# Prompt attention loop: new order of probability transposes, value matmuls and PSUM evacuations on the tensor and scalar engines

A Trainium2 kernel in raw Bass, reviewed for correctness before it was run.

## The reference

~~~python
import functools
import jax, jax.numpy as jnp
from jax import lax
import numpy as np
D_MODEL = 1024
BATCH = 1
SEQ = 512
DEPTH = 2
DEC_BATCH = 8
DEC_SEQ = 4
PAST_LEN = 2048
PAGE_SIZE = 128
HEAD_DIM = 64
N_HEADS_A = 6
D_A = N_HEADS_A * HEAD_DIM
D_B = 384
N_BLOCKS_B = 6
BLOCK_B = D_B // N_BLOCKS_B
N_HEADS_C = 4
DK_C = 64
DV_C = 64
D_C = N_HEADS_C * DV_C
D_MIX = D_A + D_B + D_C
DILATED_CONFIGS = ((128, 1), (512, 4), (2048, 16))
MAX_WINDOW = 2048
LOCAL_BLK = 128
CONV_W = 4
LRU_C = 8.0
MLSTM_CHUNK = 128
D_FF = 2816
D_PLE = 256
EPS = 1e-6
NEG = -1e30
SPLIT_SIZES = (D_A, D_A, D_A, D_B, D_B, D_C, D_C, D_C, D_C, N_HEADS_C, N_HEADS_C)
SPLIT_IDX = tuple(int(s) for s in np.cumsum(SPLIT_SIZES)[:-1])
N_IN = int(sum(SPLIT_SIZES))
kernel_name = "hybrid_dilated_rglru_mlstm_step"
def _rms(x, g):
    xf = x.astype(jnp.float32)
    y = xf * lax.rsqrt(jnp.mean(jnp.square(xf), axis=-1, keepdims=True) + EPS)
    return (y * g.astype(jnp.float32)).astype(x.dtype)
def _swiglu(x, wg, wu, wd):
    return (jax.nn.silu(x @ wg) * (x @ wu)) @ wd
def _dilated_prompt(q, k, v, window, dil):
    B, S, H, Dh = q.shape
    L = S // dil
    nb = -(-L // LOCAL_BLK)
    Lp = nb * LOCAL_BLK
    n_back = window // dil
    def to_blocks(t):
        t = t.reshape(B, L, dil, H, Dh)
        t = jnp.pad(t, ((0, 0), (0, Lp - L), (0, 0), (0, 0), (0, 0)))
        return t.reshape(B, nb, LOCAL_BLK, dil, H, Dh)
    def with_prev(t):
        prev = jnp.pad(t, ((0, 0), (1, 0), (0, 0), (0, 0), (0, 0), (0, 0)))[:, :nb]
        return jnp.concatenate([prev, t], axis=2)
    qb = to_blocks(q)
    kb = with_prev(to_blocks(k))
    vb = with_prev(to_blocks(v))
    s = jnp.einsum('bnqrhd,bnkrhd->bnrhqk', qb, kb).astype(jnp.float32) * (Dh ** -0.5)
    qi = jnp.arange(LOCAL_BLK)[:, None]
    ki = jnp.arange(2 * LOCAL_BLK)[None, :]
    dist = LOCAL_BLK + qi - ki
    band = (dist >= 0) & (dist <= n_back)
    not_first = jnp.arange(nb)[:, None, None] > 0
    valid = band[None] & (not_first | (ki >= LOCAL_BLK)[None])
    valid = valid[None, :, None, None]
    s = jnp.where(valid, s, NEG)
    m = jnp.max(s, axis=-1)
    p = jnp.where(valid, jnp.exp(s - m[..., None]), 0.0)
    den = jnp.sum(p, axis=-1)
    num = jnp.einsum('bnrhqk,bnkrhd->bnqrhd', p, vb.astype(jnp.float32))
    num = num.reshape(B, Lp, dil, H, Dh)[:, :L].reshape(B, S, H, Dh)
    def stat(t):
        return jnp.transpose(t, (0, 1, 4, 2, 3)).reshape(B, Lp, dil, H)[:, :L].reshape(B, S, H)
    return num, stat(m), stat(den)
def _dilated_sample(q, kc, vc, window, dil):
    B, T, H, Dh = q.shape
    W = kc.shape[1] - T
    n = window // dil + 1
    idx = W + jnp.arange(T)[:, None] - dil * jnp.arange(n)[None, :]
    valid = (idx >= 0)[None, :, None, :]
    flat = jnp.maximum(idx, 0).reshape(-1)
    kg = jnp.take(kc, flat, axis=1).reshape(B, T, n, H, Dh)
    vg = jnp.take(vc, flat, axis=1).reshape(B, T, n, H, Dh)
    s = jnp.einsum('bthd,btnhd->bthn', q, kg).astype(jnp.float32) * (Dh ** -0.5)
    s = jnp.where(valid, s, NEG)
    m = jnp.max(s, axis=-1)
    p = jnp.where(valid, jnp.exp(s - m[..., None]), 0.0)
    den = jnp.sum(p, axis=-1)
    num = jnp.einsum('bthn,btnhd->bthd', p, vg.astype(jnp.float32))
    return num, m, den
def _combine(parts):
    M = functools.reduce(jnp.maximum, [m for _, m, _ in parts])
    num = sum(nm * jnp.exp(m - M)[..., None] for nm, m, _ in parts)
    den = sum(d * jnp.exp(m - M) for _, m, d in parts)
    return num / den[..., None]
def _lin_op(left, right):
    a1, b1 = left
    a2, b2 = right
    return a1 * a2, a2 * b1 + b2
def _rglru(xb, conv_buf, h0, w):
    B, T, _ = xb.shape
    xp = jnp.concatenate([conv_buf.astype(xb.dtype), xb], axis=1)
    xc = w['conv_b'] + sum(xp[:, j:j + T] * w['conv_w'][j] for j in range(CONV_W))
    new_buf = xp[:, T:]
    xr = xc.reshape(B, T, N_BLOCKS_B, BLOCK_B)
    r = jax.nn.sigmoid(jnp.einsum('btnc,ncd->btnd', xr, w['w_rg_a']).reshape(B, T, D_B) + w['b_rg_a'])
    i = jax.nn.sigmoid(jnp.einsum('btnc,ncd->btnd', xr, w['w_rg_x']).reshape(B, T, D_B) + w['b_rg_x'])
    log_a = -LRU_C * r.astype(jnp.float32) * jax.nn.softplus(-w['lru_lambda'].astype(jnp.float32))
    a = jnp.exp(log_a)
    b = jnp.sqrt(-jnp.expm1(2.0 * log_a)) * (i * xc).astype(jnp.float32)
    b = b.at[:, 0].add(a[:, 0] * h0.astype(jnp.float32))
    _, h = lax.associative_scan(_lin_op, (a, b), axis=1)
    return h, h[:, -1], new_buf
def _mlstm_chunk(carry, inp):
    C, n, m = carry
    q, k, v, ig, lf = inp
    L = q.shape[1]
    b = jnp.cumsum(lf, axis=1)
    Dm = b[:, :, None, :] - b[:, None, :, :] + ig[:, None, :, :]
    causal = jnp.tril(jnp.ones((L, L), dtype=bool))[None, :, :, None]
    Dm = jnp.where(causal, Dm, NEG)
    inter = b + m[:, None, :]
    mt = jnp.maximum(inter, jnp.max(Dm, axis=2))
    Wt = jnp.exp(Dm - mt[:, :, None, :])
    wi = jnp.exp(inter - mt)
    A = Wt * jnp.einsum('bthd,bshd->btsh', q, k)
    num = jnp.einsum('btsh,bshd->bthd', A, v) + wi[..., None] * jnp.einsum('bthk,bhkv->bthv', q, C)
    den = jnp.sum(A, axis=2) + wi * jnp.einsum('bthk,bhk->bth', q, n)
    h = num / jnp.maximum(jnp.abs(den), jnp.exp(-mt))[..., None]
    m_new = mt[:, -1]
    ws = jnp.exp(b[:, -1:] - b + ig - m_new[:, None])
    wc = jnp.exp(b[:, -1] + m - m_new)
    C_new = wc[..., None, None] * C + jnp.einsum('bsh,bshk,bshv->bhkv', ws, k, v)
    n_new = wc[..., None] * n + jnp.einsum('bsh,bshk->bhk', ws, k)
    return (C_new, n_new, m_new), h
def _mlstm(q, k, v, ig, lf, C0, n0, m0):
    B, T = q.shape[:2]
    chunk = MLSTM_CHUNK if T % MLSTM_CHUNK == 0 else T
    nc = T // chunk
    def split(t):
        t = t.astype(jnp.float32)
        return jnp.moveaxis(t.reshape((B, nc, chunk) + t.shape[2:]), 1, 0)
    xs = (split(q), split(k), split(v), split(ig), split(lf))
    (C, n, m), h = lax.scan(_mlstm_chunk, (C0, n0, m0), xs)
    h = jnp.moveaxis(h, 0, 1).reshape(B, T, N_HEADS_C, DV_C)
    return h, C, n, m
def _token_mixing(u, w, cache):
    B, T, _ = u.shape
    z = u @ w['w_in']
    qa, ka, va, xb, gb, qc, kc, vc, oc, ic, fc = jnp.split(z, SPLIT_IDX, axis=-1)
    qa = qa.reshape(B, T, N_HEADS_A, HEAD_DIM)
    ka = ka.reshape(B, T, N_HEADS_A, HEAD_DIM)
    va = va.reshape(B, T, N_HEADS_A, HEAD_DIM)
    if cache is None:
        parts = [_dilated_prompt(qa, ka, va, wd, dl) for wd, dl in DILATED_CONFIGS]
        keep = min(MAX_WINDOW, T)
        new_k, new_v = ka[:, T - keep:], va[:, T - keep:]
        conv_buf = jnp.zeros((B, CONV_W - 1, D_B), u.dtype)
        h0 = jnp.zeros((B, D_B), jnp.float32)
        C0 = jnp.zeros((B, N_HEADS_C, DK_C, DV_C), jnp.float32)
        n0 = jnp.zeros((B, N_HEADS_C, DK_C), jnp.float32)
        m0 = jnp.zeros((B, N_HEADS_C), jnp.float32)
    else:
        k_cache, v_cache, conv_buf, h0, C0, n0, m0 = cache
        kcat = jnp.concatenate([k_cache.astype(ka.dtype), ka], axis=1)
        vcat = jnp.concatenate([v_cache.astype(va.dtype), va], axis=1)
        parts = [_dilated_sample(qa, kcat, vcat, wd, dl) for wd, dl in DILATED_CONFIGS]
        new_k, new_v = ka, va
    ya = _rms(_combine(parts).reshape(B, T, D_A).astype(u.dtype), w['g_out_a'])
    hb, hT, new_buf = _rglru(xb, conv_buf, h0, w)
    yb = _rms(jax.nn.gelu(gb) * hb.astype(u.dtype), w['g_out_b'])
    qc = qc.reshape(B, T, N_HEADS_C, DK_C)
    kc = kc.reshape(B, T, N_HEADS_C, DK_C) * (DK_C ** -0.5)
    vc = vc.reshape(B, T, N_HEADS_C, DV_C)
    igc = ic.astype(jnp.float32) + w['b_mlstm_i'].astype(jnp.float32)
    lfc = jax.nn.log_sigmoid(fc.astype(jnp.float32) + w['b_mlstm_f'].astype(jnp.float32))
    hc, C1, n1, m1 = _mlstm(qc, kc, vc, igc, lfc, C0.astype(jnp.float32),
                            n0.astype(jnp.float32), m0.astype(jnp.float32))
    hc = jax.nn.sigmoid(oc).reshape(B, T, N_HEADS_C, DV_C) * hc.astype(u.dtype)
    yc = _rms(hc, w['g_out_c'].reshape(N_HEADS_C, DV_C)).reshape(B, T, D_C)
    y = jnp.concatenate([ya, yb, yc], axis=-1) @ w['w_out']
    return y, (new_k, new_v, new_buf, hT, C1, n1, m1)
def _layer(x, pe, w, cache):
    f1 = _swiglu(_rms(x, w['g_f1_pre']), w['w_f1_gate'], w['w_f1_up'], w['w_f1_down'])
    x = x + 0.5 * _rms(f1, w['g_f1_post'])
    ymix, st = _token_mixing(_rms(x, w['g_mix_pre']), w, cache)
    x = x + _rms(ymix, w['g_mix_post'])
    f2 = _swiglu(_rms(x, w['g_f2_pre']), w['w_f2_gate'], w['w_f2_up'], w['w_f2_down'])
    x = x + 0.5 * _rms(f2, w['g_f2_post'])
    gate = jax.nn.sigmoid(_rms(x, w['g_ple_pre']) @ w['w_ple_gate'])
    x = x + _rms(gate * (pe.astype(x.dtype) @ w['w_ple_proj']), w['g_ple_post'])
    return x, st
def setup_inputs(seed: int = 0) -> dict:
    key = jax.random.key(seed)
    keys = iter(jax.random.split(key, 64))
    f32 = jnp.float32
    def nrm(shape, scale):
        return jax.random.normal(next(keys), shape, f32) * scale
    def gain(shape):
        return 1.0 + nrm(shape, 0.02)
    W_BUF = min(MAX_WINDOW, PAST_LEN)
    u = jax.random.uniform(next(keys), (DEPTH, D_B), f32, minval=0.9, maxval=0.999)
    s = u ** (1.0 / LRU_C)
    lam = jnp.log(s) - jnp.log1p(-s)
    return {
        'x_prompt': nrm((BATCH, SEQ, D_MODEL), 1.0),
        'x_sample': nrm((DEC_BATCH, DEC_SEQ, D_MODEL), 1.0),
        'cache_k': nrm((DEPTH, DEC_BATCH, W_BUF, N_HEADS_A, HEAD_DIM), 1.0),
        'cache_v': nrm((DEPTH, DEC_BATCH, W_BUF, N_HEADS_A, HEAD_DIM), 1.0),
        'state_conv': nrm((DEPTH, DEC_BATCH, CONV_W - 1, D_B), 1.0),
        'state_h': nrm((DEPTH, DEC_BATCH, D_B), 0.5),
        'state_C': nrm((DEPTH, DEC_BATCH, N_HEADS_C, DK_C, DV_C), 0.3),
        'state_n': nrm((DEPTH, DEC_BATCH, N_HEADS_C, DK_C), 0.3),
        'state_m': nrm((DEPTH, DEC_BATCH, N_HEADS_C), 1.0),
        'p_prompt': nrm((DEPTH, BATCH, SEQ, D_PLE), 1.0),
        'p_sample': nrm((DEPTH, DEC_BATCH, DEC_SEQ, D_PLE), 1.0),
        'g_f1_pre': gain((DEPTH, D_MODEL)),
        'w_f1_gate': nrm((DEPTH, D_MODEL, D_FF), D_MODEL ** -0.5),
        'w_f1_up': nrm((DEPTH, D_MODEL, D_FF), D_MODEL ** -0.5),
        'w_f1_down': nrm((DEPTH, D_FF, D_MODEL), D_FF ** -0.5),
        'g_f1_post': gain((DEPTH, D_MODEL)),
        'g_mix_pre': gain((DEPTH, D_MODEL)),
        'w_in': nrm((DEPTH, D_MODEL, N_IN), D_MODEL ** -0.5),
        'conv_w': nrm((DEPTH, CONV_W, D_B), CONV_W ** -0.5),
        'conv_b': nrm((DEPTH, D_B), 0.01),
        'w_rg_a': nrm((DEPTH, N_BLOCKS_B, BLOCK_B, BLOCK_B), BLOCK_B ** -0.5),
        'b_rg_a': nrm((DEPTH, D_B), 0.01),
        'w_rg_x': nrm((DEPTH, N_BLOCKS_B, BLOCK_B, BLOCK_B), BLOCK_B ** -0.5),
        'b_rg_x': nrm((DEPTH, D_B), 0.01),
        'lru_lambda': lam,
        'b_mlstm_i': nrm((DEPTH, N_HEADS_C), 0.1),
        'b_mlstm_f': jnp.linspace(3.0, 6.0, N_HEADS_C, dtype=f32)[None] + nrm((DEPTH, N_HEADS_C), 0.1),
        'g_out_a': gain((DEPTH, D_A)),
        'g_out_b': gain((DEPTH, D_B)),
        'g_out_c': gain((DEPTH, D_C)),
        'w_out': nrm((DEPTH, D_MIX, D_MODEL), D_MIX ** -0.5),
        'g_mix_post': gain((DEPTH, D_MODEL)),
        'g_f2_pre': gain((DEPTH, D_MODEL)),
        'w_f2_gate': nrm((DEPTH, D_MODEL, D_FF), D_MODEL ** -0.5),
        'w_f2_up': nrm((DEPTH, D_MODEL, D_FF), D_MODEL ** -0.5),
        'w_f2_down': nrm((DEPTH, D_FF, D_MODEL), D_FF ** -0.5),
        'g_f2_post': gain((DEPTH, D_MODEL)),
        'g_ple_pre': gain((DEPTH, D_MODEL)),
        'w_ple_gate': nrm((DEPTH, D_MODEL, D_MODEL), D_MODEL ** -0.5),
        'w_ple_proj': nrm((DEPTH, D_PLE, D_MODEL), D_PLE ** -0.5),
        'g_ple_post': gain((DEPTH, D_MODEL)),
    }
def reference(x_prompt, x_sample, cache_k, cache_v, state_conv, state_h, state_C, state_n, state_m,
              p_prompt, p_sample, g_f1_pre, w_f1_gate, w_f1_up, w_f1_down, g_f1_post, g_mix_pre,
              w_in, conv_w, conv_b, w_rg_a, b_rg_a, w_rg_x, b_rg_x, lru_lambda, b_mlstm_i, b_mlstm_f,
              g_out_a, g_out_b, g_out_c, w_out, g_mix_post, g_f2_pre, w_f2_gate, w_f2_up, w_f2_down,
              g_f2_post, g_ple_pre, w_ple_gate, w_ple_proj, g_ple_post):
    xp, xs = x_prompt, x_sample
    sp = [[] for _ in range(7)]
    ss = [[] for _ in range(7)]
    for i in range(DEPTH):
        w = dict(
            g_f1_pre=g_f1_pre[i], w_f1_gate=w_f1_gate[i], w_f1_up=w_f1_up[i], w_f1_down=w_f1_down[i],
            g_f1_post=g_f1_post[i], g_mix_pre=g_mix_pre[i], w_in=w_in[i], conv_w=conv_w[i],
            conv_b=conv_b[i], w_rg_a=w_rg_a[i], b_rg_a=b_rg_a[i], w_rg_x=w_rg_x[i], b_rg_x=b_rg_x[i],
            lru_lambda=lru_lambda[i], b_mlstm_i=b_mlstm_i[i], b_mlstm_f=b_mlstm_f[i],
            g_out_a=g_out_a[i], g_out_b=g_out_b[i], g_out_c=g_out_c[i], w_out=w_out[i],
            g_mix_post=g_mix_post[i], g_f2_pre=g_f2_pre[i], w_f2_gate=w_f2_gate[i],
            w_f2_up=w_f2_up[i], w_f2_down=w_f2_down[i], g_f2_post=g_f2_post[i],
            g_ple_pre=g_ple_pre[i], w_ple_gate=w_ple_gate[i], w_ple_proj=w_ple_proj[i],
            g_ple_post=g_ple_post[i])
        xp, st_p = _layer(xp, p_prompt[i], w, None)
        cache_i = (cache_k[i], cache_v[i], state_conv[i], state_h[i], state_C[i], state_n[i], state_m[i])
        xs, st_s = _layer(xs, p_sample[i], w, cache_i)
        for j in range(7):
            sp[j].append(st_p[j])
            ss[j].append(st_s[j])
    k_prompt, v_prompt, conv_prompt, h_prompt, C_prompt, n_prompt, m_prompt = [jnp.stack(a) for a in sp]
    k_sample, v_sample, conv_sample, h_sample, C_sample, n_sample, m_sample = [jnp.stack(a) for a in ss]
    return (xp, xs, k_prompt, v_prompt, k_sample, v_sample, conv_prompt, conv_sample,
            h_prompt, h_sample, C_prompt, C_sample, n_prompt, n_sample, m_prompt, m_sample)
_drawn_inputs = setup_inputs
def setup_inputs(seed=0):
    import zlib
    import numpy as np
    out = dict(_drawn_inputs(seed))
    spreads = {}
    factors = {'g_f1_post': 2.974,
     'b_rg_a': 24.224,
     'b_rg_x': 8.0,
     'g_out_a': 18.238,
     'g_out_b': 16.651,
     'g_out_c': 21.08,
     'g_mix_post': 3.218,
     'g_f2_pre': 5.156,
     'g_f2_post': 7.713,
     'g_ple_pre': 25.114,
     'g_ple_post': 11.722}
    for name, (base, spread) in spreads.items():
        noise = np.random.default_rng([zlib.crc32(name.encode()), seed]).standard_normal(out[name].shape)
        drawn = base * np.exp(spread * noise) if base else spread * noise
        out[name] = __import__('jax').numpy.asarray(drawn.astype(out[name].dtype))
    for name, factor in factors.items():
        out[name] = (out[name] * factor).astype(out[name].dtype)
    return out
~~~

## The kernel before

This version passed the check below.

Parts that the change does not touch are left out, as marked.

~~~python
import numpy as np
from contextlib import ExitStack
import concourse.bass as bass
from concourse import mybir
F32 = mybir.dt.float32
F32R = mybir.dt.float32r
ALU = mybir.AluOpType
ACT = mybir.ActivationFunctionType
EXP_LN = "natural_log_exp_and_others"
P = 128
DEPTH, D, SEQ, NB, NT = 2, 1024, 512, 8, 4
TOK = SEQ + NB * NT
HALF = TOK // 2
DFF, HD, HA, HC, DB, DPLE = 2816, 64, 6, 4, 384, 256
KT = D // P
FT = DFF // P
W_BUF = 2048
KEYS = 512 + 384
KEYS_NEW = 16
KS = KEYS + KEYS_NEW
EPS = 1e-6
NEG = -1e30
LOW = -3.0e38
SCALE = HD ** -0.5
ZXB, ZGB, ZGATE, ZQC, ZKC, ZVC, ZOC, ZQ, ZK, ZV, NZ = 0, 3, 6, 7, 9, 11, 13, 15, 18, 21, 24
Z_ORDER = (*range(ZXB, ZQC), ZOC, ZOC + 1, *range(ZQC, ZOC), *range(ZV, NZ), *range(ZK, ZV), *range(ZQ, ZK))
E_TURN, E_ROWS, E_MEM = 15, 16, 18
C_UP, C_DOWN, C_IN, C_OUT, C_PJ, C_PG = 2 * FT, 3 * KT, NZ, KT, 2, KT
CH_F1 = 0
CH_D1 = CH_F1 + C_UP
CH_IN = CH_D1 + C_DOWN
CH_OUT = CH_IN + C_IN
CH_F2 = CH_OUT + C_OUT
CH_D2 = CH_F2 + C_UP
CH_PJ = CH_D2 + C_DOWN
CH_PG = CH_PJ + C_PJ
CHUNKS = CH_PG + C_PG
DOWN_BLOCKS = (8, 7, 7)
C_OA = KT // 2
X_F1, X_D1, X_IN, X_OB = CH_F1, CH_D1, CH_IN, CH_OUT
X_OA = X_OB + KT
X_F2 = X_OA + C_OA
X_D2 = X_F2 + C_UP
X_PJ = X_D2 + C_DOWN
X_PG = X_PJ + C_PJ
X_ALL = X_PG + C_PG
A_BLOCKS = DB // P
B_BLOCKS = KT - A_BLOCKS
(G_F1PRE, G_F1POST, G_MIXPRE, G_MIXPOST, G_F2PRE, G_F2POST, G_PLEPRE, G_PLEPOST) = range(0, 64, 8)
CONV_W, CONV_B, B_RA, B_RX, LAM, G_A, G_B, G_C, B_I, B_F, NPAR = 64, 76, 79, 82, 85, 88, 91, 94, 96, 97, 98
D_HALF1, D_HALF2, D_SPNEG, D_SPPOS, ND = 0, 8, 16, 19, 22
K_ID, K_ONE, K_BLK = 0, 128, 256
K_PADD, K_PMUL = 384, 896
K_SADD = 1408
K_SMUL = K_SADD + KS
K_SELH = K_SMUL + KS
K_SEL2 = K_SELH + 512
K_RST = K_SEL2 + 256
RING = 4
NCONST = K_RST + TOK
CON = K_SADD - SEQ
S_CP, S_CS, S_HP, S_HS, NSB = 0, 9, 81, 84, 108
GELU_1 = 2.0 * (2.0 / np.pi) ** 0.5
GELU_3 = GELU_1 * 0.044715
PAIRS = 12
STEPS_A = 15
S_KA, S_KB, S_MAX, S_SUM, S_TURN = (2, 5), (3, 7), (3, 7), (4, 8), (5, 11)
S_VA, S_VB, S_COPY, S_OUT = (8, 12), (10, 13), (10, 13), (11, 14)
KV_HALF = 3 * KEYS // 2
N_F1, N_MIX, N_OUT, N_F2, N_PLE = 0, 2 * KT, 4 * KT, 5 * KT, 7 * KT
TAIL = (1, 4, 1, 1)
SQ_AT = [sum(KT + n for n in TAIL[:m]) for m in range(5)]
ADD_AT = [sum(KT - 3 + n for n in TAIL[:m]) for m in range(5)]
TAIL_AT = [sum(TAIL[:m]) for m in range(5)]
# ... lines 75 to 80 left out
EARLY = ((3, ZGB, ZXB), (4, ZGB + 1, ZXB + 1), (5, ZGB + 2, ZXB + 2), (6, ZVC, ZKC), (7, ZVC + 1, ZKC + 1))
Y_TILES = (ZGATE, ZQC, ZQC + 1, ZOC, ZOC + 1)
FILL_STEP, FILL_END = 3, 12
LINKS_ACT, LINKS_DVE, LINKS_POOL, LINKS_PE = 17, 59, 1, 0
# ... lines 85 to 101 left out
def build(nc, I, O):
    x_in, weights, par, rgw, consts, pe_in = I["x"], I["weights"], I["par"], I["rgw"], I["consts"], I["pe"]
    ctx = ExitStack()
    with ctx:
# ... lines 106 to 192 left out
        counts, _, _ = place("counts", [P, SEQ], at=a_xh)
        ptp = [place(f"ptp_{i}", [P, 2, 4, P], at=a)[0] for i, a in enumerate((a_e, a_sq))]
        ps_, _, _ = place("psm", [P, KS], at=a_r)
        ge, _, e = place("ge", [P, 3, TOK], at=a_sq)
# ... lines 197 to 199 left out
        psum = ctx.enter_context(nc.psum_tensor("psum", [P, 8, 512], F32))
# ... lines 201 to 204 left out
        Y_FF, Y_Z = ([v[:, k] for k in range(KT)] for v in (y_ff, y_z))
        Y_OUT = [xl_y[:, k] for k in range(3)] + [z2[:, k] for k in Y_TILES]
# ... lines 207 to 213 left out
        def signal(name, per_layer, unit=1):
            return Signal(ctx.enter_context(nc.semaphore(name)), per_layer, unit)
# ... lines 216 to 304 left out
        ml_ready = signal("mask_logs_ready", 1)
        s_done = signal("scores_done", PAIRS)
        rm_ready = signal("row_max_found", 24)
        mx_ready = signal("row_max_ready", 24)
        e_ready = signal("exp_ready", 24)
        ri_ready = signal("row_sum_inverse_ready", 24)
        p_done = signal("probs_ready", 24)
        pt_done = signal("probs_transposed", 24)
        pt_ready = signal("probs_token_major", 24)
        o_done = signal("attention_out_done", PAIRS)
        o_ready = signal("attention_out_ready", PAIRS)
        smx_ready = signal("sample_row_max_ready", 2)
        se_ready = signal("sample_exp_ready", 2)
# ... lines 318 to 330 left out
        gst_done = signal("group_mean_done", 4)
        gr_ready = signal("group_rstd_ready", 4)
        block = ctx.enter_context(nc.Block())
        @block.sync
# ... lines 335 to 419 left out
        def _(pe):
# ... lines 421 to 470 left out
            def gate_up(L, s):
                G = L * X_ALL + (X_F1, X_F2)[s]
# ... lines 473 to 529 left out
            def mix_tensor(pe, L):
                G = L * X_ALL + X_IN
# ... lines 532 to 657 left out
                for t in range(4):
# ... lines 659 to 663 left out
                    if t == 1:
                        pe.wait_ge(z_ready.sem, z_ready.at(L, E_MEM + 2))
                        group_mean(T(0), ones, [z2[:, k] for k in range(ZXB, ZXB + 3)], 1)
                        pe.wait_ge(gr_ready.sem, gr_ready.at(L, 1))
                z_tile(E_MEM + 4, 0)
                read(4)
# ... lines 670 to 676 left out
                def fill(u, bank):
                    d, h = u // 2, u % 2
                    G = L * X_ALL + X_OB + d
# ... lines 680 to 691 left out
                def scores(j):
# ... lines 693 to 700 left out
                    ins.then_inc(s_done.sem, 1)
                def turn(j):
                    if j == 0:
                        pe.wait_ge(tm_ready.sem, tm_ready.at(L, 11))
                    for u in (2 * j, 2 * j + 1):
                        pe.wait_ge(p_done.sem, p_done.at(L, u + 1))
                        if j:
                            pe.wait_ge(pt_ready.sem, pt_ready.at(L, u - 1))
                        for kb in range(j % 4 + 1):
                            ins = pe.transpose(psum[:, 4 + u % 2, kb * P:(kb + 1) * P],
                                               pp[:, u % 4, kb * P:(kb + 1) * P], ident)
                        ins.then_inc(pt_done.sem, 1)
                def values(j):
                    c, qb = j // 4, j % 4
                    pe.wait_ge(pt_ready.sem, pt_ready.at(L, 2 * j + 2))
                    if j:
                        pe.wait_ge(o_ready.sem, o_ready.at(L, j))
                    for kb in range(qb + 1):
                        for p, r in enumerate(half_rows):
                            h = 2 * c + p
                            ins = pe.matmul(psum[r, 6, 0:P], vt[:, kb, h * HD:(h + 1) * HD],
                                            ptp[j % 2][:, p, kb, :], start=(kb == 0), stop=(kb == qb))
                    ins.then_inc(o_done.sem, 1)
                cut = KS // 2
                def key_rows(half):
                    pieces = []
                    for c in range(3):
                        for k0, k1 in ((0, cut), (cut, KEYS)):
                            lo_, hi_ = max(k0, KV_HALF * half - c * KEYS), min(k1, KV_HALF * (half + 1) - c * KEYS)
                            if lo_ < hi_:
                                pieces.append((c, lo_, hi_, 2 + k0 // cut, lo_ - k0))
                    return pieces
                def sample_scores(g, half):
                    if half == 0 and g:
                        pe.wait_ge(spt_ready.sem, spt_ready.at(L, 2))
                    if half == 0 and g == 0:
                        pe.wait_ge(q_ready.sem, q_ready.at(L, 1))
                    for j in range(4):
                        pe.wait_ge(kv_loaded[half][j].sem, kv_loaded[half][j].at(L, g + 1))
                    pe.nop(nofuse=True)
                    for c, k0, k1, bank, o in key_rows(half):
                        at = c * KEYS + k0 - half * KV_HALF
                        for j in range(4):
                            ins = pe.matmul(psum[32 * j:32 * j + 32, bank, o:o + k1 - k0], qbd[:, 4 * g + j, c, :],
                                            kv[:, half, j, at:at + k1 - k0], start=(c == 0), stop=(c == 2))
                    if half:
                        for c in range(3):
                            new = z[:, ZK + c, SEQ + KEYS_NEW * g:SEQ + KEYS_NEW * (g + 1)]
                            for j in range(4):
                                ins = pe.matmul(psum[32 * j:32 * j + 32, 3, KEYS - cut:KS - cut],
                                                qbd[:, 4 * g + j, c, :], new, start=(c == 0), stop=(c == 2))
                    ins.then_inc(kv_used.sem, 1)
                def sample_turn(g):
                    pe.wait_ge(sp_done.sem, sp_done.at(L, g + 1))
                    if g:
                        pe.wait_ge(so_ready.sem, so_ready.at(L, 1))
                    for q in range(2):
                        for kb in range(4 * q, 4 * q + 4):
                            n = P if kb < 7 else KEYS_NEW
                            ins = pe.transpose(psum[0:n, 2 + q, kb % 4 * P:(kb % 4 + 1) * P],
                                               ps_[:, kb * P:kb * P + n], ident)
                        ins.then_inc(spt_done.sem, 1)
                def sample_values(g, half):
                    if half == 0:
                        pe.wait_ge(spt_ready.sem, spt_ready.at(L, 2 * g + 2))
                        pe.wait_ge(smx_ready.sem, smx_ready.at(L, 2))
                    for j in range(4):
                        pe.wait_ge(kv_loaded[half][j].sem, kv_loaded[half][j].at(L, g + 3))
                    pe.nop(nofuse=True)
                    for kb in range(7):
                        lo_, hi_ = max(kb * 384, half * KV_HALF), min((kb + 1) * 384, (half + 1) * KV_HALF)
                        if lo_ >= hi_:
                            continue
                        for j in range(4):
                            rr = slice(32 * j, 32 * j + 32)
                            ins = pe.matmul(psum[rr, 2, lo_ - kb * 384:hi_ - kb * 384], pts[:, kb, rr],
                                            kv[:, half, j, lo_ - half * KV_HALF:hi_ - half * KV_HALF],
                                            start=(kb == 0), stop=False)
                    if half:
                        for j in range(4):
                            rr = slice(32 * j, 32 * j + 32)
                            ins = pe.matmul(psum[rr, 2, 0:384], pts[0:KEYS_NEW, 7, rr], vs[:, g, :],
                                            start=False, stop=True)
                    ins.then_inc(kv_used.sem, 1)
                def sample_out(g):
                    pe.wait_ge(so_copied.sem, so_copied.at(L, g + 1))
                    for c in range(3):
                        ins = pe.transpose(psum[:, 3, c * P:(c + 1) * P], so[:, c * P:(c + 1) * P], ident)
                    ins.then_inc(so_turned.sem, 1)
                for i in range(STEPS_A):
                    if i < PAIRS:
                        scores(i)
                    if i == 0:
                        for n in range(6):
                            turn_v(n)
                    if i == 1:
                        pe.wait_ge(tm_ready.sem, tm_ready.at(L, 11))
                        for c, t in enumerate((T(1), T(3))):
                            group_mean(t, blk, [z2[:, ZQC + c]], 4 + c)
                    if i == 2:
                        pe.wait_ge(gr_ready.sem, gr_ready.at(L, 3))
                    if 2 <= i < PAIRS + 2:
                        values(i - 2)
                    if i >= FILL_STEP:
                        fill(i - FILL_STEP, 7)
                    if 1 <= i < PAIRS + 1:
                        turn(i - 1)
                    for g in range(2):
                        if i == S_OUT[g]:
                            sample_out(g)
                    for g in range(2):
                        if i == S_TURN[g]:
                            sample_turn(g)
                    for g in range(2):
                        if i == S_KA[g]:
                            sample_scores(g, 0)
                        if i == S_KB[g]:
                            sample_scores(g, 1)
                        if i == S_VA[g]:
                            sample_values(g, 0)
                        if i == S_VB[g]:
                            sample_values(g, 1)
                pe.wait_ge(o_ready.sem, o_ready.at(L, PAIRS))
                pe.wait_ge(so_ready.sem, so_ready.at(L, 2))
                fill(FILL_END, 7)
                group_mean(T(0), ones, [xh_sq[:, k] for k in range(3)], 6)
                for u in range(FILL_END + 1, 2 * KT):
                    fill(u, 7 - (u - FILL_END))
                pe.wait_ge(gr_ready.sem, gr_ready.at(L, 4))
            def out_a(L):
                G = L * X_ALL + X_OA
                n = N_OUT + B_BLOCKS
                def done(ins, d):
                    ins.then_inc((used if d % 2 else part_done).sem, 1)
                for k in range(A_BLOCKS):
                    pe.wait_ge(nl_ready.sem, nl_ready.at(L, n + k + 1))
                    for t in range(3):
                        if k == 0:
                            pe.wait_ge(lo.sem, G + t // 2 + 1)
                            if t == 2:
                                pe.wait_ge(fill_ready.sem, fill_ready.at(L, 2 * KT))
                        ins = block3(t, G + t // 2, t % 2 * A_BLOCKS + k, xh[:, k], xl[:, k], k == 0, k == A_BLOCKS - 1)
                        if k == A_BLOCKS - 1:
                            done(ins, t)
                pe.wait_ge(lo.sem, G + 2)
                for k in range(A_BLOCKS):
                    ins = block3(3, G + 1, A_BLOCKS + k, xh[:, k], xl[:, k], k == 0, k == A_BLOCKS - 1)
                done(ins, 3)
                for h in range(2):
                    for d in range(4, KT):
                        if h == 0:
                            pe.wait_ge(lo.sem, G + d // 2 + 1)
                            pe.wait_ge(y_ready.sem, y_ready.at(L, tile_count(1, d - 4, 0)))
                        for k in range(A_BLOCKS):
                            ins = half_block(d % 4, G + d // 2, d % 2 * A_BLOCKS + k, xh[:, k], xl[:, k], h, k == 0,
                                             k == A_BLOCKS - 1)
                        if h:
                            done(ins, d)
                        else:
                            ins.then_inc(tail_done.sem, 1)
                        if h and d == 5:
                            y_mean_square(L, 1, 0)
                y_mean_square(L, 1, 1)
            for L in range(DEPTH):
                steps = Steps(pe, pe_steps, L)
                G = L * X_ALL
                gate_up(L, 0)
                down(L, 0)
                first_tiles(L, N_MIX, G + X_IN, 1, 0)
                for e in range(4, E_TURN):
                    pe.wait_ge(z_ready.sem, z_ready.at(L, e - 3 if e < 7 else e - 2))
                    n = 2 * e - 15
                    tile((e - 4) % 3, G + X_IN + e, (lambda: recurrent_gate(L, n)) if 8 <= e <= 10 else None)
                    if 7 <= e <= 9:
                        recurrent_gate(L, n + 1)
                mix_tensor(pe, L)
                out_a(L)
                gate_up(L, 1)
                down(L, 1)
                pe.wait_ge(p_ready.sem, p_ready.at(L, 2))
                for d in range(KT):
                    c = G + X_PJ + d // 4
                    pe.wait_ge(lo.sem, c + 1)
                    if d < 3:
                        pe.wait_ge(y_ready.sem, y_ready.at(L, tile_count(2, 5 + d, 1)))
                    else:
                        pe.wait_ge(pj_ready.sem, pj_ready.at(L, d - 2))
                    for k in range(2):
                        ins = block3(1 + d % 3, c, d % 4 * 2 + k, ph[:, k], pl[:, k], k == 0, k == 1)
                    ins.then_inc((used if d % 4 == 3 else pj_done).sem, 1)
                    if d == 1:
                        y_mean_square(L, 2, 1)
                pe.wait_ge(pj_ready.sem, pj_ready.at(L, KT))
                first_tiles(L, N_PLE, G + X_PG, 3)
                for d in range(4, KT):
                    pe.wait_ge(pg_ready.sem, pg_ready.at(L, d - 3))
                    if d < KT - 1:
# ... lines 898 to 907 left out
        def _(act):
            def split(G):
# ... lines 910 to 914 left out
                n = width(G)
                act.copy(wh[:, G % RING, 0:n], raw[:, G % 2, 0:n]).then_inc(hi.sem, 1)
            def square(L, m, k, src, h=None):
                if k >= 2:
# ... lines 919 to 938 left out
            def gate_up(L, s):
                G = L * X_ALL + (X_F1, X_F2)[s]
# ... lines 941 to 943 left out
                for f in range(FT):
# ... lines 945 to 948 left out
                    act.wait_ge(h_ready.sem, h_ready.at(L, t + 1))
                    act.copy(hh[:, f], act_out[:, f % 2]).then_inc(hh_ready.sem, 1)
                    if f < FT - 1:
                        split(G + 2 * f + 6)
# ... lines 953 to 963 left out
            def out_a(L):
                G = L * X_ALL + X_OA
# ... lines 966 to 984 left out
            def group_rstd(L, n, dst, t, width):
                act.wait_ge(gst_done.sem, gst_done.at(L, n))
                steps.link(act.activation(dst, t, ACT.Ln, bias=EPS, scale=1.0 / width))
                act.activation(dst, dst, ACT.Exp, scale=-0.5).then_inc(gr_ready.sem, 1)
            def early_hi(L, n):
                act.wait_ge(n_ready.sem, n_ready.at(L, n + 1))
                act.copy(zr[:, EARLY[n][2]], z2[:, EARLY[n][1]]).then_inc(nh_ready.sem, 1)
            def recurrent_sigmoid(L, n):
                j, i = n // 2, n % 2
# ... lines 994 to 1005 left out
                        ins = act.activation(bv[:, j, :], gt[:, j, 0, :], ACT.Tanh,
                                             scale=dc2[:, L, D_SPPOS + j:D_SPPOS + j + 1])
                    ins.then_inc(ab_ready.sem, 1)
                elif step == 2:
                    for j in range(3):
                        ins = act.activation(av[:, j, :], gt[:, j, 0, :], ACT.Exp,
                                             scale=dc2[:, L, D_SPNEG + j:D_SPNEG + j + 1])
                    ins.then_inc(ab_ready.sem, 1)
                elif step == 4:
                    act.wait_ge(bb_ready.sem, bb_ready.at(L, 1))
                    act.activation(bv[:], gt[:, :, 0, :], ACT.Sqrt).then_inc(bs_ready.sem, 1)
            def mix_scalar(L):
                G = L * X_ALL + X_IN
                def spread_exp(t):
                    n = P if t < 4 else 32
                    act.wait_ge(gb_done.sem, gb_done.at(L, t + 1))
                    if t:
                        act.wait_ge(kw_ready.sem, kw_ready.at(L, t))
                    for h in range(HC):
                        ins = act.activation(wt[0:n, h, 0:n], psum[0:n, 2, h * P:h * P + n], ACT.Exp,
                                             scale=-1.0, bias=gc[0:n, t, h:h + 1])
                    ins.then_inc(we_ready.sem, 1)
                for e in range(1, 8):
                    split(G + e + RING)
                recurrent_sigmoid(L, 0)
                recurrent_sigmoid(L, 1)
                recurrent_scalar(L, 0)
                split(G + 8 + RING)
                recurrent_sigmoid(L, 2)
                recurrent_sigmoid(L, 3)
                split(G + 9 + RING)
                recurrent_sigmoid(L, 4)
                act.wait_ge(z_ready.sem, z_ready.at(L, 9))
                act.activation(z[:, ZOC:ZOC + 2, :], z[:, ZOC:ZOC + 2, :], ACT.Sigmoid).then_inc(oc_ready.sem, 1)
                recurrent_sigmoid(L, 5)
                recurrent_scalar(L, 1)
                split(G + 10 + RING)
                recurrent_scalar(L, 2)
                split(G + 11 + RING)
                recurrent_scalar(L, 4)
                split(G + 12 + RING)
                act.preload_act_table_set(EXP_LN)
                split(G + 13 + RING)
                act.wait_ge(fb_ready.sem, fb_ready.at(L, 1))
                steps.link(act.activation(dw[:], dw[:], ACT.Exp, scale=-1.0))
                act.activation(dw[:], dw[:], ACT.Ln, bias=1.0).then_inc(fe_ready.sem, 1)
                split(G + 14 + RING)
                for t in range(5):
                    r = slice(0, P) if t < 4 else slice(0, 32)
                    act.wait_ge(tm_done.sem, tm_done.at(L, t + 1))
                    act.mul(kc[r, t, :], psum[r, 4 + t % 4, 0:256], SCALE)
                    act.copy(va[r, t, :, 0:HD],
                             psum[r, 4 + t % 4, 256:512].rearrange("p (h d) -> p h d", h=HC)).then_inc(tm_ready.sem, 1)
                split(G + 15 + RING)
                split(G + 16 + RING)
                split(G + 17 + RING)
                for w, dst in enumerate((wi, em)):
                    for c in range(2):
                        act.wait_ge(wb_done.sem, wb_done.at(L, 2 * w + c + 1))
                        act.activation(dst[:, c, :].rearrange("p (h n) -> p h n", h=2), T(2 + c), ACT.Exp,
                                       scale=(1.0, -1.0)[w]).then_inc(wb_ready.sem, 1)
                act.wait_ge(gc_ready.sem, gc_ready.at(L, 1))
                spread_exp(0)
                for t in range(4):
                    spread_exp(t + 1)
                    if t == 2:
                        for n in range(3):
                            early_hi(L, n)
                    split(G + E_MEM + t + RING)
                    if t == 0:
                        act.wait_ge(b_done.sem, b_done.at(L, 1))
                        for k in range(3):
                            act.activation(z2[:, ZXB + k], z2[:, ZGB + k], ACT.Square).then_inc(gs_ready.sem, 1)
                    if t == 1:
                        group_rstd(L, 1, acc[:], T(0), DB)
                split(G + E_MEM + 4 + RING)
                act.wait_ge(used.sem, used.at(L, X_OB))
                for n in range(6):
                    act.wait_ge(tm_done.sem, tm_done.at(L, 6 + n))
                    b = 4 + (5 + n) % 4
                    if n < 4:
                        act.copy(vt[:, n, :], psum[:, b, 0:384]).then_inc(tm_ready.sem, 1)
                    else:
                        act.copy(vs[:, n - 4, :], psum[0:KEYS_NEW, b, 0:384]).then_inc(tm_ready.sem, 1)
                G = L * X_ALL + X_OB
                split(G + 3)
                act.wait_ge(c_done.sem, c_done.at(L, 1))
                for c in range(2):
                    act.activation(z2[:, ZQC + c], z2[:, ZVC + c], ACT.Square).then_inc(gs_ready.sem, 1)
                for i in range(STEPS_A):
                    if i < PAIRS:
                        n = (i % 4 + 1) * P
                        for u in (2 * i, 2 * i + 1):
                            act.wait_ge(mx_ready.sem, mx_ready.at(L, u + 1))
                            act.activation(pp[:, u % 4, 0:n], pp[:, u % 4, 0:n], ACT.Exp, scale=SCALE,
                                           bias=stat[:, u % 4, 1:2],
                                           accum_out=stat[:, u % 4, 2:3]).then_inc(e_ready.sem, 1)
                    if i == 1:
                        for c in range(2):
                            group_rstd(L, 2 + c, z2[:, ZOC + c], T(1 + 2 * c), HD)
                    if i == 2:
                        for c in range(2):
                            early_hi(L, 3 + c)
                    if i >= FILL_STEP:
                        u = i - FILL_STEP
                        d, h = u // 2, u % 2
                        if h:
                            act.wait_ge(used.sem, used.at(L, X_OB + d + 1))
                        else:
                            act.wait_ge(fill_done.sem, fill_done.at(L, d + 1))
                        act.copy(Y_OUT[d][:, h, :], psum[:, 7, 0:HALF]).then_inc(fill_ready.sem, 1)
                        if h and d < 5:
                            split(G + d + RING)
                    if 1 <= i < PAIRS + 1:
                        j = i - 1
                        n = j % 4 + 1
                        if j >= 2:
                            act.wait_ge(o_done.sem, o_done.at(L, j - 1))
                        for p in range(2):
                            u = 2 * j + p
                            act.wait_ge(pt_done.sem, pt_done.at(L, u + 1))
                            act.copy(ptp[j % 2][:, p, 0:n, :],
                                     psum[:, 4 + p, 0:n * P].rearrange("p (k n) -> p k n", n=P)) \
                               .then_inc(pt_ready.sem, 1)
                    if i == 0:
                        act.wait_ge(mk_ready.sem, mk_ready.at(L, 1))
                        act.activation(sample_counts[:], sample_counts[:], ACT.Ln).then_inc(ml_ready.sem, 1)
                    for g in range(2):
                        if i == S_MAX[g]:
                            act.wait_ge(smx_ready.sem, smx_ready.at(L, g + 1))
                            act.activation(ps_[:, :], ps_[:, :], ACT.Exp, scale=SCALE, bias=stat[:, 4, 1:2],
                                           accum_out=stat[:, 4, 2:3]).then_inc(se_ready.sem, 1)
                        if i == S_TURN[g]:
                            for q in range(2):
                                act.wait_ge(spt_done.sem, spt_done.at(L, 2 * g + q + 1))
                                if g:
                                    act.wait_ge(kv_used.sem, kv_used.at(L, 6))
                                src = psum[:, 2 + q, :].rearrange("p (k n) -> p k n", n=P)
                                if q == 0:
                                    act.copy(pts[:, 0:4, :], src).then_inc(spt_ready.sem, 1)
                                else:
                                    act.copy(pts[:, 4:7, :], src[:, 0:3, :])
                                    act.copy(pts[0:KEYS_NEW, 7, :], src[0:KEYS_NEW, 3, :]).then_inc(spt_ready.sem, 1)
                act.wait_ge(o_ready.sem, o_ready.at(L, PAIRS))
                act.wait_ge(so_ready.sem, so_ready.at(L, 2))
                act.wait_ge(sc_stored.sem, sc_stored.at(L, 3))
                for k in range(3):
                    act.activation(xh_sq[:, k], z2[:, ZV + k], ACT.Square).then_inc(gs_ready.sem, 1)
                split(G + KT + 1)
                group_rstd(L, 4, gr[:], T(0), DB)
                for k in range(A_BLOCKS):
                    act.wait_ge(n_ready.sem, n_ready.at(L, B_BLOCKS + k + 1))
                    act.copy(xh[:, k], act_out[:, k % 2]).then_inc(nh_ready.sem, 1)
                split(G + KT + 2)
                split(G + KT + 3)
            def first_x():
                for h in range(2):
                    for k in range(KT):
                        if h == 0:
                            act.wait_ge(x_loaded[k // 2].sem, 16)
                        x_hi(0, 0, k, h)
                    split(2 + h)
            act.preload_act_table_set(EXP_LN)
            act.wait_ge(par_loaded.sem, 16)
            split(0)
            split(1)
            act.wait_ge(lam_ready.sem, 1)
            act.activation(sp[:, :, 1, :], sp[:, :, 0, :], ACT.Exp, scale=-1.0).then_inc(lam_exp.sem, 1)
            for L in range(DEPTH):
                steps = Steps(act, act_steps, L)
                G = L * X_ALL
                if L == 0:
                    first_x()
                gate_up(L, 0)
                if L == 0:
                    act.wait_ge(counts_ready.sem, 1)
                    act.activation(counts[:], counts[:], ACT.Ln).then_inc(counts_log.sem, 1)
                c = G + X_D1
                out_tiles(L, 0, Y_FF, c)
                half_square(L, 0, KT - 1, Y_FF, 0)
                post_rstd(L, 0, 0)
                split(c + 21 + RING)
                enter(L, 1, L, 0, 0, [0])
                split(c + 22 + RING)
                enter(L, 1, L, 0, 0, range(1, 4))
                half_square(L, 0, KT - 1, Y_FF, 1)
                enter(L, 1, L, 0, 0, [4, 5])
                post_rstd(L, 0, 1)
                enter(L, 1, L, 0, 0, [6, 7])
                split(c + 23 + RING)
                enter(L, 1, L, 0, 1, range(KT))
                split(G + X_IN + 4)
                pre_rstd(L, 1)
                mix_scalar(L)
                out_a(L)
                gate_up(L, 1)
                act.wait_ge(pe_loaded.sem, pe_loaded.at(L, 1))
                act.wait_ge(hl_ready.sem, hl_ready.at(L, 2 * FT))
                act.copy(ph[:], pe_raw[:]).then_inc(p_ready.sem, 1)
                c = G + X_D2
                out_tiles(L, 2, Y_FF, c)
                def embedding(d):
                    if d % 4 == 3:
                        act.wait_ge(used.sem, used.at(L, X_PJ + d // 4 + 1))
                    else:
                        act.wait_ge(pj_done.sem, pj_done.at(L, d - d // 4 + 1))
                    act.copy(y_z[:, d], T(1 + d % 3)).then_inc(pj_ready.sem, 1)
                    if d % 4 == 3:
                        split(G + X_PJ + d // 4 + RING)
                half_square(L, 2, KT - 1, Y_FF, 0)
                post_rstd(L, 2, 0)
                split(c + 21 + RING)
                enter(L, 3, L, 2, 0, [0])
                split(c + 22 + RING)
# ... lines 1220 to 1265 left out
        def _(ve):
# ... lines 1267 to 1421 left out
            def mix_vector(L):
                link = steps.link
                pc = pc2[:, L]
                E = L * X_ALL + X_IN + RING
# ... lines 1426 to 1593 left out
                for t in range(4):
                    if t == 2:
                        ve.wait_ge(gr_ready.sem, gr_ready.at(L, 1))
                        for n in range(3):
                            early_normed(L, n, acc[:])
# ... lines 1599 to 1640 left out
                for i in range(STEPS_A):
                    if 1 <= i < PAIRS + 1:
                        pair = (2 * i - 2, 2 * i - 1)
                        n = ((i - 1) % 4 + 1) * P
# ... lines 1645 to 1647 left out
                        for u in pair:
                            ve.wait_ge(ri_ready.sem, ri_ready.at(L, u + 1))
                            by_sum(stat[:, u % 4], pp[:, u % 4, 0:n]).then_inc(p_done.sem, 1)
                    if i < PAIRS:
                        n = (i % 4 + 1) * P
                        pair = (2 * i, 2 * i + 1)
                        ve.wait_ge(s_done.sem, s_done.at(L, i + 1))
                        if i >= 2:
                            ve.wait_ge(pt_done.sem, pt_done.at(L, 2 * i - 2))
                        ve.nop(nofuse=True)
                        for u in pair:
# ... lines 1659 to 1675 left out
                    if i == 1:
                        ve.wait_ge(ml_ready.sem, ml_ready.at(L, 1))
                        link(ve.scalar_tensor_tensor(sample_mask[:], sample_counts[:], 1.0 / SCALE,
                                                     sample_mask[:], ALU.mult, ALU.add))
                        ve.wait_ge(gr_ready.sem, gr_ready.at(L, 3))
                        for c in range(2):
                            early_normed(L, 3 + c, z2[:, ZOC + c])
                    if i == 2:
                        for c in range(2):
                            early_lo(L, 3 + c)
                        weight_lo(L * X_ALL + X_OB + 3)
                    if 2 <= i < PAIRS + 2:
                        j = i - 2
                        ve.wait_ge(o_done.sem, o_done.at(L, j + 1))
                        ve.tensor_copy(z[:, ZV + j // 4, j % 4 * P:(j % 4 + 1) * P], psum[:, 6, 0:P]) \
                          .then_inc(o_ready.sem, 1)
# ... lines 1692 to 1738 left out
                weight_lo(L * X_ALL + X_OA + 1)
                ve.wait_ge(gr_ready.sem, gr_ready.at(L, 4))
                normed(0)
                normed(1)
# ... lines 1743 to 1762 left out
            for L in range(DEPTH):
                steps = Steps(ve, dve_steps, L)
                G = L * X_ALL
# ... lines 1766 to 1968 left out
OUTPUTS = dict(x=(P, KT, 2, HALF), k=(DEPTH, P, 3, TOK), v=(DEPTH, P, 3, TOK), sb=(DEPTH, P, NSB),
               cp=(DEPTH, P, 2, HD + 1), cs=(DEPTH, P, NB, 2, HD + 1), m=(DEPTH, HC, 1 + NB))
def kernel(**inputs):
# ... lines 1972 to 1975 left out
    ins = {n: nc.dram_tensor(f"in_{n}", list(a.shape), F32, kind="ExternalInput").ap() for n, a in arrays.items()}
    outs = {n: nc.dram_tensor(f"out_{n}", list(s), F32, kind="ExternalOutput").ap() for n, s in OUTPUTS.items()}
# ... lines 1978 to 2000 left out
~~~

## The change

The change shortens the software pipeline of the twelve prompt attention pairs by one step. The tensor engine now transposes pair `i-1` right after the scores of pair `i`, runs the output fill while the scalar engine evacuates the transposes, and multiplies pair `i-1` by its values in the same step rather than one step later. The scalar engine moves the `ptp` copies to the top of each step so that they are ready in time. The wait that frees the group-mean banks moves to step 1 along with the first value matmul.

~~~diff
--- before.py
+++ after.py
@@ -796,16 +796,16 @@
                     if i == 1:
                         pe.wait_ge(tm_ready.sem, tm_ready.at(L, 11))
                         for c, t in enumerate((T(1), T(3))):
                             group_mean(t, blk, [z2[:, ZQC + c]], 4 + c)
-                    if i == 2:
-                        pe.wait_ge(gr_ready.sem, gr_ready.at(L, 3))
-                    if 2 <= i < PAIRS + 2:
-                        values(i - 2)
+                    if 1 <= i < PAIRS + 1:
+                        turn(i - 1)
                     if i >= FILL_STEP:
                         fill(i - FILL_STEP, 7)
                     if 1 <= i < PAIRS + 1:
-                        turn(i - 1)
+                        if i == 1:
+                            pe.wait_ge(gr_ready.sem, gr_ready.at(L, 3))
+                        values(i - 1)
                     for g in range(2):
                         if i == S_OUT[g]:
                             sample_out(g)
                     for g in range(2):
@@ -1092,8 +1092,19 @@
                 act.wait_ge(c_done.sem, c_done.at(L, 1))
                 for c in range(2):
                     act.activation(z2[:, ZQC + c], z2[:, ZVC + c], ACT.Square).then_inc(gs_ready.sem, 1)
                 for i in range(STEPS_A):
+                    if 1 <= i < PAIRS + 1:
+                        j = i - 1
+                        n = j % 4 + 1
+                        if j >= 2:
+                            act.wait_ge(o_done.sem, o_done.at(L, j - 1))
+                        for p in range(2):
+                            u = 2 * j + p
+                            act.wait_ge(pt_done.sem, pt_done.at(L, u + 1))
+                            act.copy(ptp[j % 2][:, p, 0:n, :],
+                                     psum[:, 4 + p, 0:n * P].rearrange("p (k n) -> p k n", n=P)) \
+                               .then_inc(pt_ready.sem, 1)
                     if i < PAIRS:
                         n = (i % 4 + 1) * P
                         for u in (2 * i, 2 * i + 1):
                             act.wait_ge(mx_ready.sem, mx_ready.at(L, u + 1))
@@ -1115,19 +1126,8 @@
                             act.wait_ge(fill_done.sem, fill_done.at(L, d + 1))
                         act.copy(Y_OUT[d][:, h, :], psum[:, 7, 0:HALF]).then_inc(fill_ready.sem, 1)
                         if h and d < 5:
                             split(G + d + RING)
-                    if 1 <= i < PAIRS + 1:
-                        j = i - 1
-                        n = j % 4 + 1
-                        if j >= 2:
-                            act.wait_ge(o_done.sem, o_done.at(L, j - 1))
-                        for p in range(2):
-                            u = 2 * j + p
-                            act.wait_ge(pt_done.sem, pt_done.at(L, u + 1))
-                            act.copy(ptp[j % 2][:, p, 0:n, :],
-                                     psum[:, 4 + p, 0:n * P].rearrange("p (k n) -> p k n", n=P)) \
-                               .then_inc(pt_ready.sem, 1)
                     if i == 0:
                         act.wait_ge(mk_ready.sem, mk_ready.at(L, 1))
                         act.activation(sample_counts[:], sample_counts[:], ACT.Ln).then_inc(ml_ready.sem, 1)
                     for g in range(2):
~~~

## The check

The check is the build for the chip, then a run in the instruction-level simulator with its race detector on. The run must end, and the outputs must be finite and agree with the reference within bounds. The ways it can end:

A. it passes
B. a data race: two accesses to the same memory (SBUF, PSUM or DRAM) that nothing orders, a PSUM bank conflict among them
C. a semaphore race: a wait that different increments can meet, or an increment or clear that is not ordered with a wait and can change what the wait sees
D. deadlock or hang: instructions wait on each other for ever, whether the build finds the cycle, the simulator stops, or the run times out
E. NaN or inf turns up in an output or on the way
F. wrong values: finite, but they differ from the reference by more than the check allows
G. a read of memory that was never written or still holds another tile's data, or an access out of bounds
H. the build refuses the kernel: no space, an operand or instruction that the hardware rules do not allow, or a check of the builder such as low-precision accumulation
I. the chip stops the program with an error

## The review, before the run

Notation: PE, ACT and DVE step `i` is trip `i` of `for i in range(STEPS_A)`. The DVE program is unchanged.

**Deadlock, the largest risk.** `values(i-1)` now sits in PE step `i` and waits on two things.
- `pt_ready.at(L, 2 * j + 2)` is 2i. It comes from the copies at the top of ACT step `i`, which wait for `pt_done` up to 2i. That comes from `turn(i-1)`, placed before `fill` and `values` in the same PE step. `turn(i-1)` waits `p_done` 2i from the top of DVE step `i`, which needs the exps of ACT step `i-1`. There is no cycle.
- `o_ready.at(L, j)` is i-1, the evacuation of `values(i-2)` in DVE step `i`. Before that evacuation DVE needs `s_done` i+1 (first in PE step `i`), `pt_done` 2i-2 (`turn(i-2)`, PE step `i-1`) and `o_done` i-1 (`values(i-2)`, PE step `i-1`). All of these come earlier on PE.

**Step 1.**
- The PE order is `scores(1)`, two group means, `turn(0)`, wait `gr_ready` 3, `values(0)`.
- ACT copies pair 0, runs the exps of pair 1 (`mx_ready` 4), then both `group_rstd` calls, which raise `gr_ready` to 3.
- The exps need the row maxima of DVE step 1, which need only `scores(1)` from PE. DVE then waits on `ml_ready` (end of ACT step 0) and `gr_ready` 3. This closes.

**Step 2.** Before its first evacuation DVE does `early_lo(L, 3 + c)`. It presumably waits for ACT's `early_hi`, which runs after the pair-1 copies and pair-2 exps. Those need `turn(1)` and `scores(2)`, both ahead of `values(1)` on PE.

**PSUM bank 6.**
- `turn_v` uses banks 5, 6, 7, 4, 5, 6. ACT's copies are covered by `tm_ready` 11, waited on in step 1.
- `T(3)` most likely covers banks 6 and 7. `group_rstd` reads it with Ln before `gr_ready` reaches 3, and PE waits for that before `values(0)`.
- Later pairs wait for `o_ready`. The Trainium skill's PSUM page says engines must be kept apart by bank and quadrant; these waits cover the whole bank.

**Other banks.**
- `turn(0)` already preceded the `gr_ready` wait in the passing version, so `T(1)` and `T(3)` cannot include banks 4 or 5.
- Each later transpose waits `pt_ready.at(L, u - 1)`, the copy of unit u-2 from the same bank.
- `fill` starts at step 3 and sample scores at step 2, both after the moved wait.
- After the loop, fills into banks 6, 5 and 4 follow `o_ready` 12 and the `pt_ready` 24 taken by `values(11)`.

**`ptp` double buffer.** Copying pair `j` waits `o_done.at(L, j - 1)`, which is `values(j-2)`, the last reader of `ptp[j % 2]`. PE now issues that in step j-1, before ACT needs it in step j+1.

**Aliases of `ptp` at `a_e` and `a_sq`.**
- The first copy no longer follows the pair-1 exps. It still follows `pt_done`, hence `p_done`, hence all of DVE step 0.
- DVE's step-1 read of `sample_counts` was already unordered with the first `ptp_0` copy before the change, so the two cannot overlap there. `ptp_1` follows DVE step 1.

**`pp` slots.** DVE still waits `pt_done` 2i-2 before rewriting slots of pair i-2.

**Counts.** Twelve `values`, 24 transposes and 24 copies remain. `o_done` ends at 12, `pt_done` and `pt_ready` at 24. Each of these has one incrementing engine, and the linked `group_rstd` instructions keep their order.

**Numerics.** Operands, `start`/`stop` flags and accumulation order within each bank are unchanged.

**Least trusted place.** The new same-step dependence of `values(i-1)` on DVE's evacuation matters if DVE's sample work precedes that evacuation. A DVE wait in step 3 or 11 for PE sample work after `values` would then close a cycle. The sample code is hidden. The gap after the evacuation (lines 1692–1738) is the likely home, matching PE and ACT, where sample work ends the step. The shorter gap before it probably holds the masked row maxima and mask setup.

Chances: A 88%, B 4%, C 1%, D 4%, E 0.5%, F 1.5%, G 0.5%, H 0.3%, I 0.2%.

Forecast: A

## The result

The version passed the check. It also gave the right result on a Trainium2 chip.

## An earlier try

An earlier version of this change failed with a data race:

~~~text
PsumBankConflict: PSUM bank conflict (core 0): Activation READ(psum) and the earlier PE WRITE(psum) both use PSUM bank 6, partitions 0-31, and nothing orders them: the earlier instruction is PE instruction #4604 and engine Activation is only synchronized with PE instructions through #4603. Two engines may not access one 2048-byte PSUM bank within the same 32-partition quadrant at the same time, reads included and whether or not their bytes overlap (here partitions 0-63 on PE and 0-127 on Activation): the bank is one single-ported RAM per partition and the hardware does not arbitrate. On trn2 the NEFF runs to completion and NRT reports TRAINIUM_NC_ERROR_TYPE_PSUM_COLLISION (NRT_EXEC_COMPLETED_WITH_ERR, code 1004), a colliding read can return corrupted data and a colliding Activation or DVE write is mostly dropped; measured for every pairing of a PE write, an Activation read or write and a DVE read or write in one block, clean across quadrants and across banks. Order the two with a semaphore wait, or put them on different banks. (neuron-cc's scheduler fences such pairs, in a pass concourse does not run; Tile serializes the accesses to each PSUM bank.)
[cut]
~~~

From that version to this one:

~~~diff
--- before.py
+++ after.py
@@ -791,25 +791,25 @@
                     if i < PAIRS:
                         scores(i)
                     if i == 0:
                         for n in range(6):
                             turn_v(n)
                     if i == 1:
                         pe.wait_ge(tm_ready.sem, tm_ready.at(L, 11))
                         for c, t in enumerate((T(1), T(3))):
                             group_mean(t, blk, [z2[:, ZQC + c]], 4 + c)
-                    if i == 2:
-                        pe.wait_ge(gr_ready.sem, gr_ready.at(L, 3))
                     if 1 <= i < PAIRS + 1:
                         turn(i - 1)
                     if i >= FILL_STEP:
                         fill(i - FILL_STEP, 7)
                     if 1 <= i < PAIRS + 1:
+                        if i == 1:
+                            pe.wait_ge(gr_ready.sem, gr_ready.at(L, 3))
                         values(i - 1)
                     for g in range(2):
                         if i == S_OUT[g]:
                             sample_out(g)
                     for g in range(2):
                         if i == S_TURN[g]:
                             sample_turn(g)
                     for g in range(2):
                         if i == S_KA[g]:
~~~

## Which parts matter

Each of these was run through the same check:

- the change without its part at lines 800 to 803 (from `if i == 2:`) of the kernel before: deadlocked ("DeadlockException: Deadlock detected! / simulate(): machine quiescent with 24 timeline(s) still parked — deadlock: /   core 0 I-13841: parked on SemWait { wait: SyncWait { sync_type: semaphore, id: 207, ant_name: Some("probs_transposed"), wait_mode: sem_ge_imm, wait_value: Some(1), wait_reg: None }, receive_overhead_ns: 8 }")
- the change without its part at lines 1096 to 1096 (from `if i < PAIRS:`) of the kernel before: deadlocked ("DeadlockException: Deadlock detected! / simulate(): machine quiescent with 25 timeline(s) still parked — deadlock: /   core 0 I-13899: parked on DeviceAcquire { device: Engine { engine: Activation, component: WAIT_STAGE }, role: OTHER, parts: DeviceParts { mask: 65535, mode: 0 } }")
- the change without its part at lines 1119 to 1129 (from `if 1 <= i < PAIRS + 1:`) of the kernel before: failed with a data race ("RaceCondition: Single-core race (core 0) / READ(ptp_0_119) without proper synchronization with prior op WRITE(ptp_0_119) which is Activation instruction #302, but this READ is only synchronized with Activation instructions through #301. / Prior Instruction I-13903 : ACT TensorCopy wait:S[probs_transposed]>=1 out=[dt.float32@ptp_0_119_set:[[1024, 128], [1, 128]]] in=[dt.float32@psum_set+2048:[[4096, 128], [1, 128]]]  update:S[probs_token_major]++1")

## Why

The change passes because each new same-step dependence is met by code that comes earlier on the engine that must supply it. The gate on bank 6 also moved along with the first value matmul.

**Bank 6, which decides.** In step 1 the order on PE is the group means into `T(1)` and `T(3)`, `turn(0)`, `pe.wait_ge(gr_ready.sem, gr_ready.at(L, 3))`, then `values(0)`, which writes `psum[r, 6, 0:P]`. ACT reads `T(1)` and `T(3)` with Ln in `group_rstd`, whose Exp follows and raises `gr_ready`. So the wait puts both reads before the bank is overwritten.

The earlier try left that wait at `i == 2`, while `values` already ran at `i == 1`. It failed with "Activation READ(psum) and the earlier PE WRITE(psum) both use PSUM bank 6". The PE side was partitions 0-63, the size of one 64-row half in `values`, and the ACT side was 0-127. Reading that ACT access as the Ln of `T(3)` is an inference, since the definition of `T` is left out.

**The wait also has a lower limit.** ACT step 1 now copies pair 0 first, and those copies wait `pt_done` from `turn(0)`. Only later does ACT run `group_rstd`. Had PE waited for `gr_ready` 3 before `turn(0)`, PE would wait for ACT and ACT for `turn(0)`, which sits behind PE's wait (not run). The wait must stand after `turn(0)` and before `values(0)`.

**Transpose, copy, values.** In PE step `i`, `turn(i - 1)` comes before `values(i - 1)`. At the top of ACT step `i` the copies raise `pt_ready` to 2i, and `values` waits for exactly that. The runs with a part left out show that missing `turn` calls or missing copies deadlock and that doubled copies race; no run leaves out `values`.
- Without the early `turn`, no call of `turn` remains in the loop. ACT's first copy, at the top of step 1, waits `pt_done` 1. PE in step 1 has no `turn(0)` before its own waits. The tool shows `probs_transposed` parked at 1.
- Without the copies at the top, none remain. PE step 1 stops in `values(0)` at `pt_ready` 2, ahead of `scores(2)` in code order. ACT reaches the exps of pair 2, whose row maxima need `scores(2)`. The printed line shows only that ACT's wait stage is held; the rest is read from the code.
- With the old copies kept as well, each unit is copied twice. `pt_ready` 2 is met by the first set, and the second set writes `ptp_0` beside the reads of `values(0)`. The tool reports a `READ(ptp_0_119)` unordered with such a copy.

**Reuse.** From j = 1 on, `values(j)` waits `o_ready` j before overwriting bank 6. From j = 2 on, the copy of pair j waits `o_done.at(L, j - 1)`, which is `values(j-2)`, the last reader of `ptp[j % 2]`. DVE step `i` evacuates `values(i-2)`, which PE issued one step earlier, so DVE needs no change.

**Not settled.** The DVE sample work and the aliases of `a_e` and `a_sq` lie in lines left out. The pass says they hold, but not by which line. No run tests the ACT copies in their old place alone, so nothing shows that the move to the top is needed for correctness. No timing is shown either.

## On a chip

The version gave the right result on a Trainium2 chip, so the step from simulator to hardware is closed for that run. By the Trainium skill's PSUM page, a bank collision is not arbitrated and can return wrong data even without the error being raised near the edge of overlap. Safety on other runs therefore rests on the semaphore order in the code, not on one good output.

## The review in hindsight

The forecast was right. The step that decided it was the bank 6 paragraph: "`group_rstd` reads it with Ln before `gr_ready` reaches 3, and PE waits for that before `values(0)`." That is the order the earlier try lacked, and its bank 6 conflict fits the review's guess that `T(3)` covers that bank. The claim about bank 7 is not shown by any run.

The deadlock trace was also sound: it placed `turn(i-1)` before `values(i-1)` on PE and found DVE's evacuation fed by the previous PE step. The worry about hidden DVE sample work was fairly left open, and the pass closes it.

One small omission: the review listed "`turn(0)`, wait `gr_ready` 3, `values(0)`" without saying that the first two cannot be swapped. With ACT's copies now ahead of `group_rstd`, the swap would close a cycle. It did not affect the forecast.

## What to carry to other kernels

When work moves to an earlier loop trip, list every wait that guarded it through an old trip number and move those waits too. Here a wait left at `i == 2` became a bank conflict once the matmul ran at `i == 1`. When a producer, an evacuation and a consumer are brought into the same trip on two engines, read both programs in order and check that each call occurs exactly once: a missing one deadlocked, and a doubled one let a semaphore count pass early and raced.
